# A change to a kernel

A Trainium2 kernel in Tile. Each change is traced through the code before it is run; then its result is given, and at the end why.

## The inputs

From the reference program:

~~~python
D_MODEL = 1024
BATCH = 1
SEQ = 1024
DEPTH = 2
N_A_LAYERS = DEPTH // 2
N_B_LAYERS = DEPTH - N_A_LAYERS
CHUNK = 128
A_WIDTH = 2 * D_MODEL
A_GROUPS = 8
A_GROUP_CH = A_WIDTH // A_GROUPS
HEAD_DIM = 64
N_Q_HEADS = D_MODEL // HEAD_DIM
N_KV_HEADS = 4
Q_PER_KV = N_Q_HEADS // N_KV_HEADS
B_WIDTH = N_Q_HEADS * HEAD_DIM
KV_WIDTH = N_KV_HEADS * HEAD_DIM
WINDOW = 128
BLOCK = 128
EPS = 1e-6
kernel_name = "yoco_gmlp_swa_sink_hybrid"
_drawn_inputs = setup_inputs
def setup_inputs(seed: int = 0) -> dict:
    key = jax.random.key(seed)
    ks = jax.random.split(key, 20)
    f32 = jnp.float32
    nrm = lambda k, shape, scale: jax.random.normal(k, shape, f32) * scale
    x = jax.random.normal(ks[0], (BATCH, SEQ, D_MODEL), f32)
    a_w_in = nrm(ks[1], (N_A_LAYERS, D_MODEL, 3 * A_WIDTH), D_MODEL ** -0.5)
    a_ln_g = 1.0 + nrm(ks[2], (N_A_LAYERS, A_WIDTH), 0.05)
    a_ln_b = nrm(ks[3], (N_A_LAYERS, A_WIDTH), 0.02)
    a_w_s = nrm(ks[4], (N_A_LAYERS, A_GROUPS, CHUNK, CHUNK), CHUNK ** -0.5)
    a_b_s = 1.0 + nrm(ks[5], (N_A_LAYERS, A_GROUPS, CHUNK), 0.1)
    a_w_out = nrm(ks[6], (N_A_LAYERS, A_WIDTH, D_MODEL), A_WIDTH ** -0.5)
    a_pre_g = 1.0 + nrm(ks[7], (N_A_LAYERS, D_MODEL), 0.05)
    a_post_g = 1.0 + nrm(ks[8], (N_A_LAYERS, D_MODEL), 0.05)
    kv_norm_g = 1.0 + nrm(ks[9], (D_MODEL,), 0.05)
    w_k = nrm(ks[10], (D_MODEL, KV_WIDTH), D_MODEL ** -0.5)
    w_v = nrm(ks[11], (D_MODEL, KV_WIDTH), D_MODEL ** -0.5)
    b_w_in = nrm(ks[12], (N_B_LAYERS, D_MODEL, 2 * B_WIDTH), D_MODEL ** -0.5)
    b_sinks = nrm(ks[13], (N_B_LAYERS, N_Q_HEADS), 0.5)
    b_w_out = nrm(ks[14], (N_B_LAYERS, B_WIDTH, D_MODEL), B_WIDTH ** -0.5)
    b_pre_g = 1.0 + nrm(ks[15], (N_B_LAYERS, D_MODEL), 0.05)
    b_post_g = 1.0 + nrm(ks[16], (N_B_LAYERS, D_MODEL), 0.05)
    return {"x": x, "a_w_in": a_w_in, "a_ln_g": a_ln_g, "a_ln_b": a_ln_b, "a_w_s": a_w_s,
            "a_b_s": a_b_s, "a_w_out": a_w_out, "a_pre_g": a_pre_g, "a_post_g": a_post_g,
            "kv_norm_g": kv_norm_g, "w_k": w_k, "w_v": w_v, "b_w_in": b_w_in, "b_sinks": b_sinks,
            "b_w_out": b_w_out, "b_pre_g": b_pre_g, "b_post_g": b_post_g}
def setup_inputs(seed=0):
    import zlib
    import numpy as np
    out = dict(_drawn_inputs(seed))
    spreads = {}
    factors = {'a_ln_b': 5.672}
    for name, (base, spread) in spreads.items():
        noise = np.random.default_rng([zlib.crc32(name.encode()), seed]).standard_normal(out[name].shape)
        drawn = base * np.exp(spread * noise) if base else spread * noise
        out[name] = __import__('jax').numpy.asarray(drawn.astype(out[name].dtype))
    for name, factor in factors.items():
        out[name] = (out[name] * factor).astype(out[name].dtype)
    return out
~~~

## The kernel

This version passes the check below. Parts that the changes do not touch are left out, as marked.

~~~python
from contextlib import ExitStack
import concourse.bass as bass
import concourse.tile as tile
from concourse import mybir
from concourse._compat import with_exitstack
F32 = mybir.dt.float32
F32R = mybir.dt.float32r
BF16 = mybir.dt.bfloat16
U32 = mybir.dt.uint32
AF = mybir.ActivationFunctionType
ALU = mybir.AluOpType
P = 128
D = 1024
S = 1024
TH = 512
NH = S // TH
KT = D // P
# ... lines 18 to 26 left out
def step(*gens):
    for g in gens:
        next(g, None)
def chain(*gens):
    for g in gens:
        yield from g
def drain(g):
    for _ in g:
        pass
# ... lines 36 to 55 left out
):
    nc = tc.nc
    PS = bass.MemoryType.PSUM
    big = ctx.enter_context(tc.tile_pool(name="big", bufs=1))
    const = ctx.enter_context(tc.tile_pool(name="const", bufs=1))
    wpool = ctx.enter_context(tc.tile_pool(name="wpool", bufs=2))
    st = ctx.enter_context(tc.tile_pool(name="st", bufs=2))
    psum = ctx.enter_context(tc.tile_pool(name="psum", bufs=4, space=PS))
    dram = ctx.enter_context(tc.tile_pool(name="dram", bufs=1, space=bass.MemoryType.DRAM))
    def bank(tag, name):
        return psum.tile([P, 512], F32, tag=tag, name=name)
    h1d = [[dram.tile([P, D], F32, name=f"h1d{h}_{t}") for t in range(4)] for h in range(NH)]
# ... lines 68 to 75 left out
    def raw_tile(name):
        return wpool.tile([P, 1024], F32, tag="raw", name=f"raw_{name}", bufs=3)
    def wload(src, name):
        raw = raw_tile(name)
        dst = raw if len(src.shape) == 2 else raw.rearrange("p (m c) -> p m c", m=4)
        nc.sync.dma_start(out=dst, in_=src)
        return raw
    def split(hi, lo, src):
        nc.scalar.activation(hi, src, AF.Copy)
        nc.vector.tensor_tensor(lo, src, hi.bitcast(F32), ALU.subtract)
    def split_scaled(hi, lo, src, g):
        nc.scalar.activation(hi, src, AF.Copy, scale=g)
        nc.vector.scalar_tensor_tensor(lo, src, g, hi.bitcast(F32), ALU.mult, ALU.subtract)
    class Ring:
        def __init__(self, *places):
            self.places, self.at = places, 0
        def take(self, name):
            self.at += 1
            return self.places[(self.at - 1) % len(self.places)](name)
    def pair_of(pool, t, bufs):
        return lambda name: [pool.tile([P, 1024], F32R, tag=t + e, name=f"{t}{e}_{name}", bufs=bufs)
                             for e in ("hi", "lo")]
    class Weights:
        def __init__(self):
            self.order = []
# ... lines 101 to 119 stand in the diff
                self.load(n)
                raw, kind = self.raw[n], self.order[n][1]
                if kind in self.kept:
                    self.back(n)
                    self.done.append(self.ready[n])
                    continue
                hi, lo = w_pair(f"w{n}")
                self.done.append((hi, lo))
                halves = [slice(kk * 512, kk * 512 + 512) for kk in range(2)]
                if kind[0] in "qz":
                    hv, lv, rv = (t.rearrange("p (m k c) -> p m k c", m=4, k=2) for t in (hi, lo, raw))
                    for k in range(2):
                        split_scaled(hv[:, :, k], lv[:, :, k], rv[:, :, k], gain(G_BPRE, 2 * int(kind[2:]) + k))
# ... lines 133 to 140 stand in the diff
                    nc.sync.dma_start(out=dst, in_=t.bitcast(F32))
        def get(self):
            self.split(self.at)
# ... lines 144 to 161 stand in the diff
        weights.ahead()
        return w
    def mm3(out, a_hi, a_lo, b_hi, b_lo, start, stop):
        nc.tensor.matmul(out, lhsT=a_hi, rhs=b_hi, start=start, stop=False, skip_group_check=True)
        nc.tensor.matmul(out, lhsT=a_hi, rhs=b_lo, start=False, stop=False, skip_group_check=True)
        nc.tensor.matmul(out, lhsT=a_lo, rhs=b_hi, start=False, stop=stop, skip_group_check=True)
    def pair(tag, name):
        return (big.tile([P, KT, TH], F32R, tag=tag + "a", name=name + "_hi"),
                big.tile([P, KT, TH], F32R, tag=tag + "b", name=name + "_lo"))
    def rstd(dst, ss, name, n=4):
        nc.vector.tensor_scalar(dst, ss, 1.0 / D, EPS, ALU.mult, ALU.add)
        nc.gpsimd.tensor_tensor(dst, dst, nhalf[:, :n], ALU.pow)
    def sumsq(acc, src, name):
        j = st.tile([P, src.shape[-1]], BF16, tag="junk", name=f"junk_{name}", bufs=1)
        nc.scalar.activation(j, src, AF.Square, accum_out=acc)
    def load_tok(src, name):
        t = st.tile([P, D], F32, tag="xt", name=name)
        nc.sync.dma_start(out=t, in_=src)
        return t
# ... lines 181 to 183 left out
    def add(out, a, b, op, eng=None):
        (eng or nc.vector).tensor_tensor(out, a, b, op)
    def copy(out, a):
        nc.scalar.activation(out, a, AF.Copy)
# ... lines 188 to 192 left out
        hi, lo = (t[:, 0:src.shape[-1]] for t in ring.take(name))
        split(hi, lo, src)
        return hi, lo
    def load(t, src):
        nc.sync.dma_start(out=t, in_=src)
        return t
    def sum_tile(name):
        return st.tile([P, 1024], F32, tag="xt", name=name)
    SLOT = {1: "P2a", 2: "P2b", 6: "P0a", 5: "P0b", 7: "P3a", 4: "P3b"}
    T = {}
    def t_alloc(m):
        if m in SLOT:
            t = big.tile([P, 2, HT, TH], F32R, tag=SLOT[m], name=f"T{m}")
# ... lines 206 to 212 stand in the diff
    vd = [dram.tile([NB, P, 512], F32, name=f"vd{i}") for i in range(4)]
    td = {m: dram.tile([8, P, TH], F32, name=f"td{m}") for m in range(1, 8)}
    def x_stats(h, raws):
        ss = const.tile([P, 4], F32, name=f"ssx{h}")
        for t in range(4):
            xs = load(raws.take(f"xs{h}_{t}"), xrow(h, t))
# ... lines 219 to 228 left out
            dg = st.tile([P, 2, 4, P], F32R, tag="xt", name=f"dg{h}")
# ... lines 230 to 242 left out
    uv = uv_ctx.enter_context(tc.tile_pool(name="uv", bufs=1, reuse_waits="tile"))
    def shared(i, shape, dtype, name):
        return uv.tile(shape, dtype, tag=f"shared{i}", name=name)
    def v_layer(ahead):
        vp_ctx = ExitStack()
        vp = vp_ctx.enter_context(tc.tile_pool(name="vp", bufs=1, reuse_waits="tile"))
        slots = [shared(i, [P, 4, TH], F32, f"vslot{i}") for i in range(2)]
# ... lines 250 to 322 left out
        def done(out, src, i, j, t, Q, put_off=False):
# ... lines 324 to 327 left out
        ORDER = (1, 2, 5, 6, 7, 4, 3)
        steps = [(Q, m, u) for Q in range(2) for m in ORDER for u in range(2)]
        ready = {}
# ... lines 331 to 356 left out
        ready[0] = p0
# ... lines 358 to 360 left out
        ready[1] = split_piece(pieces, r1_, "v1")
# ... lines 362 to 413 left out
                        e6 = big.tile([P, 4, TH], F32, tag="P1_3", name=f"ve6_{Q}")
# ... lines 415 to 441 left out
    def uz_layer():
        w = pair_of(wpool, "w", 2)
        def half_of(i):
            def take(name):
                t = shared(i, [P, 2, 1024], F32R, f"uzhilo{i}_{name}")
                return [t[:, 0], t[:, 1]]
            return take
        pieces = Ring(w, half_of(0), w, half_of(1))
        slots, taken = [], [0]
# ... lines 451 to 492 left out
        def product(q, m, ps, first):
            hi, lo = ops[q][m]
            for k in range(HT):
                cs = slice(k * P, (k + 1) * P)
                mm3(ps, hi[:, cs], lo[:, cs], T[m][0][:, k], T[m][1][:, k], first and k == 0, k == HT - 1)
# ... lines 498 to 545 left out
        def sums(g):
            z = grp[g][1]
            for m, d, a, b in ((5, (0, 1), (0, 1), (0, 0)), (6, (1, 1), (1, 1), (0, 1)),
                               (7, (0, 0), (1, 1), (0, 0)), (4, (1, 0), (1, 0), (1, 1))):
                add(z[d], z[a], z[b], ALU.subtract, nc.gpsimd)
                nc.sync.dma_start(out=td[m][g], in_=z[d])
# ... lines 552 to 558 left out
        yield
        prep1(0)
        yield
        prep2(0)
        yield
# ... lines 564 to 569 stand in the diff
        fetch(1)
        prev = None
        for q in range(len(quads) + 1):
            live = q < len(quads)
            if live:
# ... lines 575 to 579 left out
                copy(c[0, 0], b)
                grp[g][zz] = c
            if q > 0:
                pg, pz, pb, pcc, pc = prev
                product(q - 1, 4, pb, False)
                pc[1, 0] = slot()
# ... lines 586 to 595 stand in the diff
                scale(pc[0, 1], 1)
                if pz:
                    finish(pg, 0, 1)
                    sums(pg)
                    del grp[pg]
                else:
                    for i in range(2):
                        for j in range(2):
                            nc.scalar.activation(pc[i, j], pc[i, j], AF.Gelu_apprx_tanh)
# ... lines 605 to 614 stand in the diff
                if not last:
                    finish(g, 0, 0)
            else:
# ... lines 618 to 623 stand in the diff
                spatial(g, 1, 0)
                spatial(g, 1, 1)
            product(q, 7, b, False)
            c[1, 1] = slot()
            copy(c[1, 1], b)
# ... lines 629 to 632 left out
                if g + 1 < G:
                    group_consts(g + 1)
            if last:
# ... lines 636 to 642 stand in the diff
        return g
    def yo_alloc(tags, name):
        t = [big.tile([P, 2, D], F32, tag=f"P1_{i}", name=f"{name}_{i}") for i in tags]
        return [t[i // 2][:, i % 2] for i in range(4)]
    def load_tok(src, name):
        t = st.tile([P, D], F32, tag="xt", name=name)
        nc.sync.dma_start(out=t, in_=src)
        return t
    def evac_out(yo, ss, ps, t, gd, gp, name):
        cs = slice(gd * 512, gd * 512 + 512)
        sumsq(ss[:, gd, t:t + 1], ps, f"{name}_{gd}_{t}")
        nc.vector.tensor_tensor(yo[:, cs], ps, gp[:, cs], ALU.mult)
    def chain_a(h, yo, ss, xs=None):
# ... lines 656 to 658 left out
        s1 = const.tile([P, 4], F32, tag="s1", name=f"s1_{h}")
# ... lines 660 to 667 left out
    def norm_h1(h, n, yo, order=range(4)):
        for t in order:
            xt = st.tile([P, D], F32, tag="xt", name=f"hb{h}_{t}")
# ... lines 671 to 680 left out
    def out_layer():
        op_ctx = ExitStack()
        op = op_ctx.enter_context(tc.tile_pool(name="op", bufs=1, reuse_waits="tile"))
        gp = post_gain(a_post, "gpa")
        sch = op.tile([P, 8, TH], F32, name="scho")
        hl = [big.tile([P, 4, 1024], F32R, tag=t, name=f"ohilo{t}") for t in ("P0a", "P0b")]
        more = [big.tile([P, 4, 1024], F32, tag=t, name=f"oraw{t}") for t in ("P2a", "P2b")]
        w, raw = pair_of(wpool, "w", 2), raw_of(wpool, "raw", 3)
# ... lines 689 to 691 left out
        own = [at(more[1], i, 1) for i in range(4)]
# ... lines 693 to 731 left out
        ready = {}
# ... lines 733 to 738 left out
        sums = [0]
        yo = [None, None]
        ss = [const.tile([P, 2, 4], F32, name=f"ssa{h}") for h in range(2)]
# ... lines 742 to 755 left out
                           st.tile([P, D], F32, tag="xt", name=f"xo{t}"), xrow(0, t)) for t in range(4)]
# ... lines 757 to 807 left out
        drain(side)
# ... lines 809 to 811 left out
    for _ in range(11):
# ... lines 813 to 815 left out
    drain(uz)
    uv_ctx.close()
    wc_ctx.close()
    n0, yo, ss = out_layer()
    bp = ctx.enter_context(tc.tile_pool(name="bp", bufs=1))
# ... lines 821 to 828 left out
    kh, kl = (bp.tile([P, 2, S], F32R, tag=f"k{i}", name=f"k{i}") for i in range(2))
    bp.tile([P, 2, 1024], F32R, tag="wm", name="wm_first", bufs=1)
# ... lines 831 to 836 left out
    snk = bp.tile([P, 2, 2, 2], F32, name="snk")
    for g in range(2):
        nc.vector.tensor_scalar(snk[half[g]], sall[half[g], :, :, g].rearrange("p (a c) b -> p a b c", a=2),
                                -1.0, None, ALU.mult)
# ... lines 841 to 850 stand in the diff
                    mm3(ps[i], hi[:, i, kk], lo[:, i, kk], n[0][:, k], n[1][:, k], k == 0, k == KT - 1)
                if kq == 3:
                    if (h, which, m) == (0, 0, 4) and i > 1:
                        put_off.append((evac, m + i, ps[i]))
# ... lines 855 to 859 left out
    def by_head(t):
        return t.rearrange("p k t -> p (k t)").rearrange("p (m b g t) -> p m b g t", m=4, g=2, t=P)
    def q_phase(h, n, q, *ms):
        def evac(m, ps):
            hi, lo = (by_half(t)[:, m // 2, :, m % 2] for t in q)
            split_scaled(hi, lo, ps.rearrange("p (b r) -> p b r", r=64), qsc[:, m // 4:m // 4 + 1])
        for m in ms:
            yield from qz_four(h, 0, m, n, evac)
    def z_phase(h, n, z, m0, m1):
        def evac(m, ps):
            zt = z[m // 4][:, m % 4]
            nc.scalar.activation(zt, ps, AF.Tanh, scale=0.5)
# ... lines 872 to 903 stand in the diff
            self.id = f"{b}_{p}"
        def scores(self, gp):
            b, p, q = self.b, self.p, self.q
            if gp == 0:
                pr = bp.tile([P, 1088], F32, tag="pr", name=f"pr{self.id}", bufs=2)
                self.pr = pr = pr[:, 0:8 * (P + 1)].rearrange("p (a b) -> p a b", a=8)
                self.mx = bp.tile([P, 8], F32, tag="mx", name=f"mx{self.id}", bufs=2)
# ... lines 911 to 917 stand in the diff
            for e in range(2):
                n = 2 * b + e
                for k, (w, keys) in enumerate(((q[0], kh), (q[1], kh), (q[0], kl))):
                    keys = keys[:, p].rearrange("p (n r) -> p n r", r=64)
                    if e == 0:
                        keys = keys[:, n:n - 3:-1] if n > 2 else keys[:, n::-1]
                        at = 0
                    else:
                        keys = keys[:, max(0, n - 2):n + 1]
                        at = 192 if b > 0 else 256
# ... lines 928 to 932 left out
            for par in range(2):
# ... lines 934 to 940 left out
                    nc.vector.copy_predicated(c, mrg.bitcast(U32), neg.unsqueeze(1).broadcast_to([P, 2, P]))
                kv = 2 * p + par
                for e in range(2):
# ... lines 944 to 949 stand in the diff
        def normalise(self, gp):
            at = slice(4 * gp, 4 * gp + 4)
            dn, pv = self.dn[:, at], self.pr[:, at, 0:P]
# ... lines 953 to 958 stand in the diff
                for i in range(4):
                    nc.tensor.transpose(pt[:, i], self.pr[:, 4 * gp + i, 0:P], ident)
                heads = pc[:, 4 * gp:4 * gp + 4].rearrange("p h (e r) -> p e h r", e=2)
                nc.scalar.activation(heads, pt.rearrange("p (e c) (g r) -> p e (c g) r", e=2, g=2), AF.Copy, scale=0.5)
            if self.b > 0:
                self.pp = pp = st.tile([P, 8, P], F32, tag="xt", name=f"pp{self.id}")
                nc.gpsimd.affine_select(pp, pc, [[0, 8], [-1, P]], ALU.is_ge, 0.0, base=-1, channel_multiplier=1)
            nc.gpsimd.affine_select(pc, pc, [[0, 8], [1, P]], ALU.is_ge, 0.0, base=0, channel_multiplier=-1)
        def values(self):
# ... lines 968 to 973 left out
            if b == 0:
                first = [(slice(0, P), (self.pc, b, every), None)]
            else:
                first = [(half[0], (self.pc, b, every), (self.pp, b - 1, half[0])),
                         (half[1], (self.pp, b - 1, every), (self.pc, b, late))]
            os = [bank("s", f"o{self.id}_{i}") for i in range(len(first))]
            for which in range(1 if b == 0 else 2):
                for o, (rows, *parts) in zip(os, first):
                    w, n, ts = parts[which]
                    for par in range(2):
                        vs = slice((2 * p + par) * 64, (2 * p + par) * 64 + 64)
# ... lines 985 to 1019 stand in the diff
            lo, hi = by[i - 1] if i else 0, by[i]
# ... lines 1021 to 1046 stand in the diff
        what(*args)
        for ins in list(nc.cur_bb.bb.instructions)[start:]:
            e = str(ins.engine).split('.')[-1]
            if e in PINS or what.__name__ != "more" and e in UP:
                if e in behind:
                    tc.add_manual_dep(ins, behind[e], mybir.DependencyInfo(
                        mybir.DependencyClass.NoSync, mybir.DependencyReason.DATA), reason="held")
                behind[e] = ins.name
    def final_rstd(h, t, ss):
        er = const.tile([P, 2], F32, tag="ef", name=f"ef{h}_{t}", bufs=2)
        e, r = er[:, 0:1], er[:, 1:2]
        nc.vector.tensor_scalar(e, ss[:, 0, t:t + 1], 1.0 / D, EPS, ALU.mult, ALU.add)
# ... lines 1059 to 1228 stand in the diff
        return np.ascontiguousarray(a)
    f = np.float32
    w = i["a_w_in"][0]
# ... lines 1232 to 1238 left out
    kv = np.concatenate([i["w_k"], i["w_v"]], axis=1)
    kv = kv.reshape(4, 2, P, 512).transpose(0, 2, 1, 3).reshape(4, P, 1024)
# ... lines 1241 to 1261 left out
def kernel(**inputs):
# ... lines 1263 to 1269 left out
    for name, a in _layouts({k: _np.asarray(v) for k, v in inputs.items()}).items():
        arrays[f"in_{name}_dram"] = a
        args.append(nc.dram_tensor(f"in_{name}_dram", a.shape, _mybir.dt.from_np(a.dtype), kind="ExternalInput").ap())
    args.append(nc.dram_tensor("out_0_dram", (S, D), F32, kind="ExternalOutput").ap())
# ... lines 1274 to 1277 left out
~~~

## The check

Each version is built for the chip and then run in the instruction-level simulator with its race detector on. The run must end, and the outputs must be finite and agree with the reference within bounds. A version can fail by a data race, a semaphore race, a deadlock, NaN or inf, wrong values, a read of memory that it has not written, or a refusal by the build. The simulator fills memory that was never written with NaN and refuses most reads of bytes that still belong to an earlier tile. Tile gives a tile its slot at its first write; tiles of one tag take their slots in the order in which the code first writes them, while other ready work may be reordered; a deadlock over slots is found when the kernel is built.

## Change 1, to the kernel above

~~~diff
--- before.py
+++ after.py
@@ -101,19 +101,18 @@
             q, z = ([(wqz[i, m:m + 4, :, kq * 256:kq * 256 + 256].rearrange("m p c -> p m c"), f"{'qz'[i]}{m}{kq}")
                      for m in range(0, 8, 4) for kq in range(4)] for i in range(2))
             kv = [(wkv[kp], f"kv{kp}") for kp in range(4)]
-            self.order += q + kv + z + kv + q[:4] + z[:4] + q[4:] + z[4:]
-            for d in ([wo_b[0, u] for u in range(4)], sd[1]):
-                self.order += [(a, "o") for a in d]
-            self.kept, self.raw, self.done, self.at, self.ready = {}, {}, [], 0, {}
+            self.order += q + z[:4] + kv + z[4:] + q + z
+            self.order += [(None, f"o{m}{u}") for m in (4, 2, 5, 1, 7, 6, 3) for u in range(2)]
+            self.kept, self.raw, self.done, self.at, self.ready = dict(od), {}, [], 0, {}
         def back(self, i):
             for n in range(20 + len(self.ready), i + 1):
-                self.ready[n] = w_ring.take(f"w{n}")
+                self.ready[n] = (w_ring if n < 36 else o_ring).take(f"w{n}")
                 for t, src in zip(self.ready[n], self.kept[self.order[n][1]]):
                     nc.sync.dma_start(out=t.bitcast(F32), in_=src)
         def load(self, i):
             for n in range(len(self.raw), min(i, len(self.order) - 1) + 1):
                 src, kind = self.order[n]
-                self.raw[n] = None if 20 <= n < 40 else wload(src, f"w{n}")
+                self.raw[n] = None if n >= 20 else wload(src, f"w{n}")
         def split(self, i):
             while len(self.done) <= min(i, len(self.order) - 1):
                 n = len(self.done)
@@ -133,8 +132,6 @@
                 elif kind[:2] == "kv":
                     for kk, cs in enumerate(halves):
                         split_scaled(hi[:, cs], lo[:, cs], raw[:, cs], gain(G_KV, 2 * int(kind[2:]) + kk))
-                else:
-                    split(hi, lo, raw)
                     continue
                 self.kept[kind] = [dram.tile([P, 1024], F32, name=f"kept{n}_{i}") for i in range(2)]
                 for t, dst in zip((hi, lo), self.kept[kind]):
@@ -144,18 +141,20 @@
             self.at += 1
             return self.done[self.at - 1]
         def ahead(self):
-            self.split(self.at + (20 <= self.at < 39))
-            if 17 <= self.at < 39:
-                self.back(20 if self.at < 20 else min(self.at + 2, 39))
+            self.split(self.at + (20 <= self.at))
+            if 17 <= self.at:
+                self.back(20 if self.at < 20 else min(self.at + 2, len(self.order) - 1))
             self.load(self.at + 2)
     def gain(c, k):
         return gn[:, c + k:c + k + 1]
-    sd = [None] + [[dram.tile([P, 1024], F32, name=f"sd{i}_{u}") for u in range(2)] for i in range(1, 5)]
+    od = {f"o{m}{u}": [dram.tile([P, 1024], F32, name=f"od{m}{u}_{i}") for i in range(2)]
+          for m in range(1, 8) for u in range(2)}
     w_pair = pair_of(wpool, "w", 2)
     w_raw = lambda name: [wpool.tile([P, 1024], F32R, tag="raw", name=f"raw_{name}_{i}", bufs=3) for i in range(2)]
     w_more = lambda name: bp.tile([P, 2, 1024], F32R, tag="wm", name=f"wm_{name}", bufs=1).rearrange(
         "p i c -> i p c")
     w_ring = Ring(w_more, w_raw, w_pair, w_pair)
+    o_ring = Ring(w_more, w_pair, w_pair)
     weights = Weights()
     def wnext():
         w = weights.get()
@@ -206,7 +205,8 @@
             T[m] = (t[:, 0], t[:, 1])
         else:
             T[m] = tuple(big.tile([P, HT, TH], F32R, tag=f"P1_{i}", name=f"T{m}_{i}") for i in range(2))
-    rx = [const.tile([P, 4], F32, name=f"rx{h}") for h in range(NH)]
+    rxs = const.tile([P, NH, 4], F32, name="rx")
+    rx = [rxs[:, h] for h in range(NH)]
     r1 = [const.tile([P, 4], F32, name=f"r1_{h}") for h in range(NH)]
     mv = const.tile([P, NB, 2], F32, name="mv")
     ve = const.tile([P, NB], F32, name="ve")
@@ -564,6 +564,7 @@
         up_ctx = ExitStack()
         up = up_ctx.enter_context(tc.tile_pool(name="up", bufs=1, reuse_waits="tile"))
         more = up.tile([P, 6, TH], F32, name="uz_slots")
+        sums_b = presum(up.tile([P, 11, P], F32R, name="presum"))
         four = big.tile([P, 4, TH], F32, tag="P1_3", name="uz_slots4")
         slots += [more[:, i] for i in range(6)] + [four[:, i] for i in range(4)]
         group_consts(0)
@@ -586,10 +587,12 @@
                 add(pc[1, 0], pb, bc[:, 0], ALU.mult)
                 if pz:
                     finish(pg, 1, 0)
+            step(sums_b)
             last = q == len(quads) - 1
             if live and not last:
                 second(q, c)
                 prep1(q + 1)
+            step(sums_b)
             if q > 0:
                 product(q - 1, 3, pcc, False)
                 add(pc[0, 1], pc[0, 1], pcc, ALU.add)
@@ -605,10 +608,12 @@
                 del ops[q - 1]
             if not live:
                 break
+            step(sums_b)
             prep3(q)
             product(q, 6, b, False)
             c[0, 1] = slot()
             copy(c[0, 1], b)
+            step(sums_b)
             if zz:
                 spatial(g, 0, 0)
                 spatial(g, 0, 1)
@@ -618,6 +623,7 @@
                 normalise(g)
             cc = bank("mm", f"uc{q}")
             product(q, 5, cc, True)
+            step(sums_b)
             prep2(q + 1)
             fetch(q + 2)
             if zz:
@@ -636,7 +642,33 @@
                 second(q, c)
                 finish(g, 0, 0)
             prev = (g, zz, b, cc, c)
+            step(sums_b)
+        drain(sums_b)
         up_ctx.close()
+    def presum(t):
+        raw = [t[:, i].bitcast(F32) for i in range(7)]
+        a11, a12, a21, a22, s1, s5, s2 = raw
+        yield from range(0)
+        made = ((4, 3), (2, 6), (5, 5), (1, 4), (7, 1), (6, 2), (3, 0))
+        for n in range(16):
+            u, at = n // 8, slice(n % 8 * P, n % 8 * P + P)
+            for a, i, l in ((a21, 1, 1), (a22, 1, 0), (a11, 0, 1), (a12, 0, 0)):
+                load(a, wo_b[i, 2 * l + u][:, at])
+            yield
+            add(s1, a11, a22, ALU.add, nc.gpsimd)
+            add(s5, a11, a12, ALU.add, nc.gpsimd)
+            add(a21, a21, a11, ALU.subtract, nc.gpsimd)
+            add(a12, a12, a22, ALU.subtract, nc.gpsimd)
+            add(s2, a21, s1, ALU.add, nc.gpsimd)
+            yield
+            for part in (made[:4], made[4:]):
+                for k, (m, i) in enumerate(part):
+                    split(t[:, 7 + k], t[:, i], raw[i])
+                yield
+                for k, (m, i) in enumerate(part):
+                    for e, x in enumerate((7 + k, i)):
+                        nc.sync.dma_start(out=od[f"o{m}{u}"][e][:, at], in_=t[:, x].bitcast(F32))
+                yield
     def post_gain(src, name):
         g = const.tile([P, D], F32, tag="gpost", name=name)
         nc.sync.dma_start(out=g, in_=src.partition_broadcast(P))
@@ -841,10 +873,13 @@
     vt = big.tile([P, NB, 256], F32, tag="P1_1", name="vt")
     put_off = []
     def qz_four(h, which, m, n, evac):
-        tag = "s" if (h, which, m) in ((0, 0, 4), (0, 1, 0)) else "mm"
+        tag = "s" if (h, which, m) == (0, 0, 4) else "mm"
         ps = [bank(tag, f"qz{h}_{which}_{m + i}") for i in range(4)]
         for kq in range(4):
             hi, lo = (t.rearrange("p (m k c) -> p m k c", m=4, k=2) for t in wnext())
+            while put_off:
+                late, mm, pp = put_off.pop(0)
+                late(mm, pp)
             for i in range(4):
                 for kk in range(2):
                     k = 2 * kq + kk
@@ -872,32 +907,30 @@
             nc.vector.scalar_tensor_tensor(zt, zt, 1.0, ps, ALU.add, ALU.mult)
         for m in range(m0, m1, 4):
             yield from qz_four(h, 1, m, n, evac)
-    def kv_phase(h, n):
-        pk = [bank("mm", f"pk{h}_{i}") for i in range(2)]
-        pv = [bank("mm", f"pv{h}_{i}") for i in range(2)]
+    def kv_phase(*ns):
+        pk, pv = ([[bank(("s", "mm")[h], f"p{a}{h}_{i}") for i in range(2)] for h in range(2)] for a in "kv")
         for kp in range(4):
             hi, lo = wnext()
-            while put_off:
-                evac, m, ps = put_off.pop(0)
-                evac(m, ps)
-            for kk in range(2):
-                k = 2 * kp + kk
-                o = kk * 512
-                nh, nl = n[0][:, k], n[1][:, k]
-                for i in range(2):
-                    cs = slice(o + i * P, o + (i + 1) * P)
-                    mm3(pk[i], hi[:, cs], lo[:, cs], nh, nl, k == 0, k == KT - 1)
-                yield
-                vs = slice(o + 256, o + 512)
-                for t4 in range(4):
-                    ts_ = slice(t4 * P, (t4 + 1) * P)
-                    mm3(pv[t4 // 2][:, (t4 % 2) * 256:(t4 % 2) * 256 + 256], nh[:, ts_], nl[:, ts_],
-                        hi[:, vs], lo[:, vs], k == 0 and t4 % 2 == 0, k == KT - 1 and t4 % 2 == 1)
-                yield
-        hs = slice(h * TH, (h + 1) * TH)
-        for i in range(2):
-            split(kh[:, i, hs], kl[:, i, hs], pk[i])
-            nc.vector.tensor_copy(vt[:, h * 4 + 2 * i:h * 4 + 2 * i + 2].rearrange("p a b -> p (a b)"), pv[i])
+            for h, n in enumerate(ns):
+                for kk in range(2):
+                    k = 2 * kp + kk
+                    o = kk * 512
+                    nh, nl = n[0][:, k], n[1][:, k]
+                    for i in range(2):
+                        cs = slice(o + i * P, o + (i + 1) * P)
+                        mm3(pk[h][i], hi[:, cs], lo[:, cs], nh, nl, k == 0, k == KT - 1)
+                    yield
+                    vs = slice(o + 256, o + 512)
+                    for t4 in range(4):
+                        ts_ = slice(t4 * P, (t4 + 1) * P)
+                        mm3(pv[h][t4 // 2][:, (t4 % 2) * 256:(t4 % 2) * 256 + 256], nh[:, ts_], nl[:, ts_],
+                            hi[:, vs], lo[:, vs], k == 0 and t4 % 2 == 0, k == KT - 1 and t4 % 2 == 1)
+                    yield
+        for h in range(2):
+            hs = slice(h * TH, (h + 1) * TH)
+            for i in range(2):
+                split(kh[:, i, hs], kl[:, i, hs], pk[h][i])
+                nc.vector.tensor_copy(vt[:, h * 4 + 2 * i:h * 4 + 2 * i + 2].rearrange("p a b -> p (a b)"), pv[h][i])
     class Unit:
         def __init__(self, b, p, q, z):
             self.b, self.p, self.q, self.z = b, p, q, z
@@ -911,7 +944,7 @@
                 self.dn = bp.tile([P, 8], F32, tag="dn", name=f"dn{self.id}", bufs=2)
                 nc.vector.tensor_copy(pr[:, :, P].rearrange("p (a e c) -> p a e c", a=2, e=2),
                                       snk[:, p].unsqueeze(2).broadcast_to([P, 2, 2, 2]))
-            pr, mx, dn = self.pr, self.mx, self.dn
+            pr, mx = self.pr, self.mx
             pss = []
             for par in range(2):
                 pss.append(bank("s", f"s{self.id}_{gp}{par}"))
@@ -944,6 +977,8 @@
                     i = 4 * gp + 2 * e + par
                     nc.vector.tensor_tensor_reduce(pr[:, i, 0:P], c[:, e], bias[:, gp, e], -(4.0 ** -kv),
                                                    snk[:, p, gp, par:par + 1], ALU.add, ALU.min, mx[:, i:i + 1])
+        def exps(self, gp):
+            pr, mx, dn = self.pr, self.mx, self.dn
             for i in range(4 * gp, 4 * gp + 4):
                 nc.scalar.activation(pr[:, i], pr[:, i], AF.Exp, bias=mx[:, i:i + 1], scale=-1.0,
                                      accum_out=dn[:, i:i + 1])
@@ -953,6 +988,8 @@
             nc.vector.reciprocal(dn, dn)
             nc.vector.tensor_tensor(pv, pv, dn.unsqueeze(2).broadcast_to([P, 4, P]), ALU.mult)
         def transposes(self):
+            if self.b > 3 and self.p == 1:
+                self.d = y_again(1, self.b % 4)
             self.pc = pc = st.tile([P, 8, P], F32, tag="xt", name=f"pc{self.id}")
             for gp in range(2):
                 pt = bank("s", f"pt{self.id}_{gp}").rearrange("p (a b) -> p a b", a=4)
@@ -985,35 +1022,36 @@
                         out = o.rearrange("p (a g t) -> p a g t", a=2, g=2)[half[par], :, :, ts]
                         nc.tensor.matmul(out, lhsT=vt[rows, n, vs], rhs=heads(w, rows, par, ts),
                                          start=which == 0, stop=b == 0 or which == 1, skip_group_check=True)
-            o = os[0]
-            if b > 0:
+            self.os, self.yt = os, yt
+            if len(os) > 1:
                 o = self.pc[:, 0:4].rearrange("p a t -> p (a t)")
                 nc.scalar.activation(o, os[0], AF.Copy)
+        def gate(self):
+            b, p, q, z, os, yt = self.b, self.p, self.q, self.z, self.os, self.yt
+            o = os[0]
+            if len(os) > 1:
+                o = self.pc[:, 0:4].rearrange("p a t -> p (a t)")
                 nc.vector.tensor_tensor(o, os[1], o, ALU.add)
-            nc.vector.tensor_tensor(yt, o.rearrange("p (a b) -> p a b", a=4), yt, ALU.mult)
+            nc.vector.tensor_tensor(
+                yt, o.rearrange("p (a b) -> p a b", a=4), yt, ALU.mult)
             t = b % 4
-            def put(y, k, src):
-                hi, lo = (by_head(w)[:, 2 * k:2 * k + 2, t] for w in y)
-                split(hi, lo, src.rearrange("p (m g t) -> p m g t", m=2, g=2))
-            def mixed(a):
-                return a.rearrange("p (a t) -> p a t", t=P)
             if b < 4:
-                hi, lo = (by_head(w)[:, 2 * p:2 * p + 2, t] for w in q)
-                split(hi, lo, yt.rearrange("p (m g) t -> p m g t", m=2))
                 nc.sync.dma_start(out=yd[p][t].rearrange("p (a t) -> p a t", a=4), in_=yt)
+                if p == 1:
+                    self.put(1, yt)
+                    self.d = z[0][:, :, (b % 4) * P:(b % 4 + 1) * P]
+                    add(self.d, self.d, yt, ALU.subtract, nc.gpsimd)
             elif p == 0:
-                d = y_again(0, t)
-                add(mixed(d), yt, mixed(d), ALU.subtract, nc.gpsimd)
-                put(q, 0, d)
+                self.put(0, yt)
             else:
-                hi, lo = (by_head(w)[:, 2:4, t] for w in q)
-                split(hi, lo, yt.rearrange("p (m g) t -> p m g t", m=2))
-                e = z[0][:, :, bs_]
-                eng = nc.gpsimd if t < 3 else nc.vector
-                add(e, yt, e, ALU.subtract, eng)
-                add(yt, e, mixed(y_again(0, t)), ALU.add, eng)
-                hi, lo = (by_head(w)[:, 0:2, t] for w in q0)
-                split(hi, lo, yt.rearrange("p (m g) t -> p m g t", m=2))
+                d = self.d = self.d.rearrange("p (a t) -> p a t", t=P)
+                add(d, d, yt, ALU.add, nc.gpsimd if t < 3 else nc.vector)
+        def put(self, k, src):
+            hi, lo = (by_head(w)[:, 2 * k:2 * k + 2, self.b % 4] for w in self.q)
+            split(hi, lo, src.rearrange("p (m g) t -> p m g t", m=2))
+        def post(self):
+            if self.p == 1:
+                self.put(self.b // 4, self.d)
     def attn(units, fill, by):
         taken = [0, 0]
         def more(i, k):
@@ -1021,26 +1059,25 @@
             while taken[1] < lo + (hi - lo) * (k + 1) // 4:
                 taken[1] += 1
                 step(fill)
-        for i in range(len(units) + 2):
-            live, mid, old = i < len(units), 0 <= i - 1 < len(units), 0 <= i - 2
+        LAG = {**dict(t=1, v=2, g=2, p=2), **lags}
+        for i in range(len(units) + max(LAG.values())):
             f = iter(range(4))
-            for what in ORDER:
+            for what in ORDER if i < len(units) else "tvgpFFFF":
                 if what == "F":
                     held(more, i, next(f))
-                elif what == "0" and live:
-                    held(units[i].scores, 0)
-                elif what == "1" and live:
-                    held(units[i].scores, 1)
-                elif what == "v" and old:
-                    held(units[i - 2].values)
-                elif what == "t" and mid:
-                    held(units[i - 1].transposes)
-                elif what == "n" and live:
-                    held(units[i].normalise, 0)
-                elif what == "m" and live:
-                    held(units[i].normalise, 1)
-    PINS, UP = (), ("DVE", "Activation")
-    ORDER = "0F1FvtnmFF"
+                    continue
+                n = i - LAG.get(what, 0)
+                if 0 <= n < len(units):
+                    u = units[n]
+                    call = {"0": (u.scores, 0), "1": (u.scores, 1), "a": (u.exps, 0), "b": (u.exps, 1),
+                            "n": (u.normalise, 0), "m": (u.normalise, 1), "t": (u.transposes,), "v": (u.values,),
+                            "g": (u.gate,), "p": (u.post,)}[what]
+                    held(*call)
+    PINS, UP = ("DVE", "Activation"), ("DVE", "Activation")
+    ORDER = "0Fa1FbvgptnmFF"
+    lags = {}
+    BY = [6, 12, 19, 25, 32, 38, 45, 51, 57, 64, 71, 78, 85, 92, 99, 106, 112, 120]
+    SUMS = [(1, 0, 0, 2, 17), (1, 1, 4, 6, 18), (1, 2, 8, 10, 19), (1, 3, 12, 14, 20), (7, 0, 16, 18, 21), (7, 1, 19, 21, 24), (7, 2, 22, 24, 26), (7, 3, 25, 27, 29)]
     behind = {}
     def held(what, *args):
         start = len(nc.cur_bb.bb.instructions)
@@ -1059,170 +1096,162 @@
         nc.vector.tensor_scalar(r, ss[:, 1, t:t + 1], 1.0 / D, e, ALU.mult, ALU.add)
         nc.gpsimd.tensor_tensor(r, r, nhalf[:, 0:1], ALU.pow)
         return r
-    def final(h, t, yo, ss, r=None):
-        r = final_rstd(h, t, ss) if r is None else r
-        xt = load_tok(h1d[h][t], f"hf{h}_{t}")
+    def final(h, t, yo, r, xt):
         for i in range(2):
             cs = slice(i * 512, i * 512 + 512)
             nc.vector.scalar_tensor_tensor(yo[i], yo[i], r, xt[:, cs], ALU.mult, ALU.add)
             (nc.scalar if (h, t, i) == (1, 3, 1) else nc.sync).dma_start(
                 out=out[h * TH + t * P:h * TH + (t + 1) * P, cs], in_=yo[i])
     yd = [[dram.tile([P, 512], F32, name=f"yd{p}_{t}") for t in range(4)] for p in range(2)]
-    c11d = [dram.tile([P, 512], F32, name=f"c11d{t}") for t in range(4)]
     again = {}
     def y_again(p, t):
         r = raw_tile(f"y{p}_{t}_{len(again)}")
         again[len(again)] = r
         load(r[:, 0:512], yd[p][t])
         return r[:, 0:512]
-    def presum():
-        for u in range(2):
-            for j in range(2):
-                cs = slice(j * 512, j * 512 + 512)
-                two = [bp.tile([P, 1088], F32, tag="pr", name=f"presum{u}{j}{i}", bufs=2) for i in range(2)]
-                a11, a21, a22, a12 = (two[i][:, k * 512:k * 512 + 512] for i in range(2) for k in range(2))
-                for t, (gd, cp) in ((a21, (1, u)), (a22, (1, 2 + u)), (a11, (0, u)), (a12, (0, 2 + u))):
-                    load(t, wo_b[gd, cp][:, cs])
-                yield from range(4)
-                made = ((1, a22, a21, a22, ALU.add), (3, a21, a11, a21, ALU.subtract),
-                        (2, a11, a22, a11, ALU.subtract), (4, a12, a12, a11, ALU.subtract))
-                for i, t, l, r, op in made:
-                    add(t, l, r, op, nc.gpsimd)
-                    yield
-                yield from range(3)
-                for i, t, *_ in made:
-                    nc.sync.dma_start(out=sd[i][u][:, cs], in_=t)
-                yield from range(7)
     class Out:
         def __init__(self, q0, q1, gp, z):
-            self.q0, self.q1, self.gp, self.z = q0, q1, gp, z
+            self.q0, self.q1, self.z = q0, q1, z
+            self.gp = [gp[:, i * 512:i * 512 + 512] for i in range(2)]
             self.ss = [const.tile([P, 2, 4], F32, name=f"ssb{h}") for h in range(2)]
-        def weights(self, srcs, dst, name):
-            out = []
+        def of(self, q, k):
+            return lambda t, m: [by_head(w)[:, 2 * k + m // 2, t, m % 2] for w in q]
+        def product(self, ps, y, first, last, after):
             for u in range(2):
-                raw = wload(srcs[u], f"{name}{u}")
-                hi, lo = dst(u)
-                split(hi, lo, raw)
-                out.append((hi, lo))
-            return out
-        def ring(self, srcs, name):
-            return self.weights(srcs, lambda u: w_pair(f"{name}{u}"), name)
-        def mm(self, ps, y, k, t, m, w, start, stop):
-            hi, lo = w[m // 2]
-            cs = slice(m % 2 * 512, m % 2 * 512 + 512)
-            a = [by_head(x)[:, 2 * k + m // 2, t, m % 2] for x in y]
-            mm3(ps, a[0], a[1], hi[:, cs], lo[:, cs], start, stop)
-        def wide(self, ps, y, k, first, last):
-            w = [None, None]
-            for m in range(4):
-                if m % 2 == 0:
-                    w[m // 2] = wnext()
+                hi, lo = wnext()
                 for t in range(4):
-                    self.mm(ps[t], y, k, t, m, w, first and m == 0, last and m == 3)
-                    if t == 1:
-                        yield
+                    for m in range(2):
+                        cs = slice(m * 512, m * 512 + 512)
+                        a = y(t, 2 * u + m)
+                        mm3(ps[t], a[0], a[1], hi[:, cs], lo[:, cs], first and u + m == 0, last and u + m == 2)
+                    if u == 1:
+                        after(t, ps[t])
+                    yield
+        def square(self, h, i, t, src):
+            j = st.tile([P, 512], BF16, tag="junk", name=f"junk_b{h}{i}{t}", bufs=1)
+            nc.scalar.activation(j, src, AF.Square, accum_out=self.ss[h][:, i, t:t + 1])
+        def sums(self, plan):
+            todo = {}
+            for m, t, *at in plan:
+                for what in range(3):
+                    todo.setdefault(at[what], []).append((what, m, t))
+            raw = {}
+            for at in range(max(todo) + 1):
+                for what, m, t in todo.get(at, ()):
+                    if what == 0:
+                        raw[m, t] = y_again(m == 1, t)
+                    elif what == 1:
+                        d = self.s1[t] if m == 1 else raw[m, t]
+                        mix = [a.rearrange("p (a t) -> p a t", t=P) for a in (d, raw[m, t])]
+                        add(mix[0], mix[1], self.z[0][:, :, t * P:(t + 1) * P], ALU.add, nc.gpsimd)
+                        raw[m, t] = d
+                    else:
+                        if m not in self.o:
+                            self.o[m] = big.tile([P, 2, 4, 4, P], F32R, tag={1: "P0a", 7: "P0b"}[m], name=f"o{m}")
+                        split(*(self.o[m][:, e, t].rearrange("p m t -> p (m t)") for e in range(2)), raw[m, t])
                 yield
         def early(self):
-            q0, q1, gp, ss = self.q0, self.q1, self.gp, self.ss
-            both = big.tile([P, 2, 4, 512], F32, tag="P2a", name="m15")
-            self.m1, self.m5 = ([both[:, i, t] for t in range(4)] for i in range(2))
-            ps = [bank("mm", f"oc{t}") for t in range(4)]
-            yield from self.wide(ps, q0, 0, True, True)
-            for t in range(4):
-                copy(self.m1[t], ps[t])
-            yield from self.wide(ps, q0, 1, False, True)
-            for t in range(4):
-                sumsq(ss[0][:, 0, t:t + 1], ps[t], f"c11_{t}")
-                r = raw_tile(f"c11_{t}")[:, 0:512]
-                nc.vector.tensor_tensor(r, ps[t], gp[:, 0:512], ALU.mult)
-                nc.sync.dma_start(out=c11d[t], in_=r)
-            ps = [bank("mm", f"od{t}") for t in range(4)]
-            yield from self.wide(ps, q1, 0, True, True)
-            for t in range(4):
-                copy(self.m5[t], ps[t])
-        def late_weights(self):
-            s2 = big.tile([P, 2, 2, 1024], F32R, tag="P2b", name="s2")
-            self.w6 = self.weights(sd[2], lambda u: (s2[:, u, 0], s2[:, u, 1]), "s2")
+            gp = self.gp
+            self.rest, self.o = [], {}
+            m4, (n2, c21), (m5, self.s1) = (
+                [big.tile([P, 2 if n else 1, 4, 512], F32, tag=tag, name=f"sum{n}")[:, i] for i in range(2 if n else 1)]
+                for n, tag in enumerate(("P1_3", "P2a", "P2b")))
+            m4, n2, c21, m5, self.s1 = ([a[:, t] for t in range(4)] for a in (m4[0], n2, c21, m5, self.s1))
+            self.n2, self.m5 = n2, m5
+            def sum_operand(m):
+                return lambda t, k: [self.o[m][:, e, t, k] for e in range(2)]
+            def after2(t, p):
+                self.square(0, 1, t, p)
+                add(n2[t], m4[t], p, ALU.subtract)
+                add(c21[t], p, gp[1], ALU.mult)
+            def after5(t, p):
+                copy(m5[t], p)
+                add(m4[t], m4[t], p, ALU.subtract)
+            def after7(t, p):
+                c = m4[t]
+                add(c, c, p, ALU.add)
+                self.square(0, 0, t, c)
+                add(c, c, gp[0], ALU.mult, nc.gpsimd)
+                self.rest.append((0, t, [c, c21[t]], final_rstd(0, t, self.ss[0]),
+                                  load(raw_tile(f"hf0_{t}"), h1d[0][t])))
+                if t:
+                    final(*self.rest.pop(0))
+            def products():
+                ps = [bank("mm", f"oc{t}") for t in range(4)]
+                yield from self.product(ps, self.of(self.q0, 0), True, True, lambda t, p: copy(m4[t], p))
+                yield from self.product(ps, self.of(self.q0, 1), False, True, after2)
+                ps = [bank("mm", f"od{t}") for t in range(4)]
+                yield from self.product(ps, self.of(self.q1, 0), True, True, after5)
+                ps = [bank("mm", f"oe{t}") for t in range(4)]
+                yield from self.product(ps, sum_operand(1), True, True,
+                                        lambda t, p: add(n2[t], n2[t], p, ALU.add))
+                yield from self.product(ps, sum_operand(7), False, True, after7)
+            sums = self.sums(SUMS)
+            for _ in products():
+                step(sums)
+                yield
         def late(self):
-            q0, q1, gp, ss = self.q0, self.q1, self.gp, self.ss
-            m1, m5 = self.m1, self.m5
-            w7 = self.ring(sd[3], "s3")
-            t7, t6 = self.z
-            def operand(y, k, t, src):
-                hi, lo = (by_head(w)[:, 2 * k:2 * k + 2, t] for w in y)
-                split(hi, lo, src.rearrange("p (m g) t -> p m g t", m=2))
-            ps = [bank("mm", f"oe{t}") for t in range(4)]
+            gp, n2, m5, q1 = self.gp, self.n2, self.m5, self.q1
+            ps = [bank("s", f"of{t}") for t in range(4)]
+            xt = []
+            def after6(t, p):
+                add(n2[t], n2[t], p, ALU.add)
+            for k, _ in enumerate(self.product(ps, self.of(q1, 1), True, True, after6)):
+                if 0 < k < 5:
+                    k -= 1
+                    e, y = (w[:, :, k * P:(k + 1) * P] for w in self.z)
+                    add(e, y, e, ALU.subtract, nc.gpsimd)
+                    hi, lo = (by_head(w)[:, 0:2, k] for w in q1)
+                    split(hi, lo, e.rearrange("p (m g) t -> p m g t", m=2))
+                elif k == 0:
+                    final(*self.rest.pop(0))
+                elif k < 7:
+                    xt += [load(st.tile([P, D], F32, tag="xt", name=f"hf1_{k}"), h1d[1][k - 5])]
+            ps = [bank("mm", f"og{t}") for t in range(4)]
+            xt += [load(raw_tile(f"hf1_{t}"), h1d[1][t]) for t in (2, 3)]
+            w = [wnext() for _ in range(2)]
+            y = self.of(q1, 0)
             for t in range(4):
                 for m in range(4):
-                    self.mm(ps[t], q0, 0, t, m, self.w6, m == 0, m == 3)
-                operand(q0, 1, t, t7[:, :, t * P:(t + 1) * P])
-                add(m1[t], m1[t], ps[t], ALU.add)
-                add(m5[t], m5[t], m1[t], ALU.add, nc.gpsimd)
-            kt = [bp.tile([P, 2, S], F32R, tag=f"k{i}", name=f"a22_{i}") for i in range(2)]
-            w4 = self.weights([wo_b[1, 2 + u] for u in range(2)], lambda u: (kt[0][:, u], kt[1][:, u]), "a22")
-            ps = [bank("s", f"of{t}") for t in range(4)]
-            right = slice(512, 1024)
-            yo = yo_alloc((1, 3), "yb1")
-            for t in range(4):
-                for m in range(4):
-                    self.mm(ps[t], q0, 1, t, m, w7, m == 0, m == 3)
-                d = y_again(1, t).rearrange("p (a t) -> p a t", t=P)
-                add(d, d, t6[:, :, t * P:(t + 1) * P], ALU.subtract, nc.gpsimd)
-                operand(q1, 0, t, d)
-                c = yo[t][:, right]
-                add(c, m5[t], ps[t], ALU.add)
-                sumsq(ss[1][:, 1, t:t + 1], c, f"c22_{t}")
-                add(c, c, gp[:, right], ALU.mult, nc.gpsimd)
-            s4 = big.tile([P, 2, 2, 1024], F32R, tag="P2b", name="s4")
-            w3 = self.weights(sd[4], lambda u: (s4[:, u, 0], s4[:, u, 1]), "s4")
-            for t in range(4):
-                for m in range(4):
-                    self.mm(ps[t], q1, 0, t, m, w4, False, m == 3)
-                c = m1[t]
-                add(c, c, ps[t], ALU.add)
-                sumsq(ss[0][:, 1, t:t + 1], c, f"c21_{t}")
-                add(c, c, gp[:, right], ALU.mult, nc.gpsimd)
-                r = load(raw_tile(f"c11b_{t}")[:, 0:512], c11d[t])
-                final(0, t, [r, c], ss[0])
-            ps = [bank("mm", f"og{t}") for t in range(4)]
-            for t in range(4):
-                for m in range(4):
-                    self.mm(ps[t], q1, 1, t, m, w3, m == 0, m == 3)
-                c = yo[t][:, 0:512]
-                add(c, m5[t], ps[t], ALU.add)
-                sumsq(ss[1][:, 0, t:t + 1], c, f"c12_{t}")
-                add(c, c, gp[:, 0:512], ALU.mult)
-                final(1, t, [c, yo[t][:, right]], ss[1])
+                    hi, lo = w[m // 2]
+                    cs = slice(m % 2 * 512, m % 2 * 512 + 512)
+                    a = y(t, m)
+                    mm3(ps[t], a[0], a[1], hi[:, cs], lo[:, cs], m == 0, m == 3)
+                for i, c in enumerate((m5[t], n2[t])):
+                    add(c, c, ps[t], ALU.add)
+                    self.square(1, i, t, c)
+                c = m5[t]
+                add(c, c, gp[0], ALU.mult, nc.gpsimd if t < 3 else nc.vector)
+                r = final_rstd(1, t, self.ss[1])
+                c = n2[t]
+                add(c, c, gp[1], ALU.mult, nc.gpsimd)
+                self.rest.append((1, t, [m5[t], n2[t]], r, xt[t]))
+                if t:
+                    final(*self.rest.pop(0))
+            final(*self.rest.pop(0))
     side = chain_a(1, yo, ss)
     q0 = pair("P0", "q0")
     main = q_phase(0, n0, q0, 0, 4)
-    sums = presum()
     step(main, main)
     for _ in main:
         step(side)
-        step(sums)
     drain(side)
     gp = post_gain(b_post, "gpb")
     n1 = pair("P2", "n1")
     side = norm_h1(1, n1, yo, (2, 3, 0, 1))
     z0, z1 = ([big.tile([P, 4, TH], F32, tag=f"P1_{2 * i}", name=f"z{h}_{i}") for i in range(2)]
               for h in range(NH))
-    for _ in kv_phase(0, n0):
+    for _ in z_phase(0, n0, z0, 0, 4):
         step(side)
-        step(sums)
     drain(side)
-    for _ in z_phase(0, n0, z0, 0, 8):
-        step(sums)
-    drain(sums)
+    drain(kv_phase(n0, n1))
     q1 = pair("P3", "q1")
     last = Out(q0, q1, gp, z1)
-    fill = chain(kv_phase(1, n1), q_phase(1, n1, q1, 0), z_phase(1, n1, z1, 0, 4), q_phase(1, n1, q1, 4),
-                 z_phase(1, n1, z1, 4, 8), last.early())
+    fill = chain(z_phase(0, n0, z0, 4, 8), q_phase(1, n1, q1, 0, 4), z_phase(1, n1, z1, 0, 8), last.early())
     units = [Unit(4 * h + b, p, q, z) for h, q, z in ((0, q0, z0), (1, q1, z1)) for p in range(2) for b in range(4)]
-    attn(units, fill, [int(88 * (i + 1) / 14) for i in range(14)] + [92, 96, 100, 104])
-    drain(fill)
-    last.late_weights()
-    last.late()
+    attn(units, fill, BY)
+    held(drain, fill)
+    held(last.late)
 def _layouts(i):
     import numpy as np
     def c(a):
~~~

### Trace

1. Hunks in order.
 - Weights: new `order` (q, z[:4], kv, z[4:], q, z, 14 `o` entries), `kept = dict(od)`, `back` picks `o_ring` from n = 36, no raw loads for n >= 20, the kv branch now ends in `continue`.
 - `sd` becomes `od` (28 DRAM tiles). `o_ring` is added (tags wm, whi/wlo). `rx` becomes slices of one tile.
 - uz_layer: `presum` with an 11x128 F32R tile in pool `up`, stepped six times a trip.
 - `qz_four`: bank tag, and `put_off` popped there. `kv_phase` takes both halves (4 s and 4 mm banks).
 - Unit: exps, gate, put and post are split out, with `y_again` in transposes. attn: LAG, a tail order, and pins on DVE/Activation for `more` too.
 - Out and the main sequence: rewritten in seven products.

2. Does the weight order match consumption? The lengths are 8+4+4+4 = 20, then 8 to 28, 8 to 36, 14 to 50. The consumers are q_phase(0) 8, z_phase(0,0,4) 4, kv 4, z_phase(0,4,8) 4, q_phase(1) 8, z_phase(1) 8, then products 4,2,5,1,7 in `early` and 6,3 in `late`, two each. All 50 agree. For n >= 20 every kind is in `kept`: q and z kinds were stored at n < 20, o kinds come from `od`. The `continue` sits at the kv branch's indentation, so only kv skips storing, and kv is used once. `raw[n]` None is never read.

3. Does `o_ring` recycle a slot too early? It has 3 places, and `ahead` calls `back(at + 2)`. After get(36), at = 37 and back(39) wants the single wm slot before 36's matmuls are written in code. The first write of 39 is a DMA, which no pin holds; 36's matmuls need only 36. The DMA waits for the release and PE goes on. The pairs behave alike (40 after 37). No cycle.

4. The algebra. `presum` loads a21 = wo_b[1,2+u] = B22, a22 = B12, a11 = B21, a12 = B11. It makes s1 = B21+B12, s5 = B21+B11, a21 = B22-B21, a12 = B11-B12, s2 = B22+B12. `made` maps o4 = B12, o2 = B22+B12, o5 = B11+B21, o1 = B12+B21, o7 = B11-B12, o6 = B22-B21, o3 = B21. Operands: q0 slot 0 = y00-y01 (post), q0 slot 1 = y01, q1 slot 0 = y10, q1 slot 1 = y01+y11, sum 1 = y01+y10, sum 7 = y00+y10, and in `late` y11-y10.
 P4+P2 = y00B12+y01B22, the top right. P4-P5+P1+P7 = y00B11+y01B21, the top left. P1-P2+P6+P3 = y10B12+y11B22, and P5+P3 = y10B11+y11B21. All four are right, and `n2 = m4 - p` is -P2 as needed.

5. Presum timing: 16 pieces of 6 yields make 96; 16 full trips of 6 steps also make 96, and `drain(sums_b)` precedes `up_ctx.close()`. `split(t[:, 7 + k], t[:, i], raw[i])` writes lo over its own source only after hi exists, elementwise. The second part reuses slices 7 to 9 after their DMAs, which Tile tracks. GpSimd touches SBUF only. The pool grows by 5632 bytes; the total cannot be formed from the printed lines.

6. PSUM. The put-off evacuations of q m = 4 hold two s banks; they are popped at the first `wnext` of z_phase(0). kv_phase then takes 4 s and 4 mm banks, the allocation's 8. The second sum reuses the same bank with start false after a DVE read; the Trainium skill's PSUM page allows a synchronised read in the middle of a group, and Tile places the wait.

7. Do z0 and z1, sharing tags P1_0 and P1_2, collide under the pins? The yield lines of `qz_four` are left out; 16 yields per call give 80 before `early` plus 5x8 = 120, equal to BY's last entry. z1[0]'s first write is then step 61. At i = 9, F targets are 58, 60, 62, 64, and v, g, p of unit 7 (last user of z0[0], through `self.d`) stand before the third F. So z0 is finished first. q1 is complete at step 48, before unit 8 at i = 8 (51 taken).

8. `early` index k is step 81+k. P4 and P2 read q0 at 0..15; o1 is first written in P0a at 17 and o7 in P0b at 21. P1 reads o1 from 24 (last split at 20), P7 reads o7 from 32 (last split 29). z1[0] block 3 is gated at i = 13; the sum uses it at index 14, i = 14. P5 reads q1 slot 0 from index 16, after all p = 0 gates. n1 in P2 is last read at step 80.

9. Raw tag, 3 slots. At i = 15, F0 loads m7t1: y13, m7t0, m7t1 make 3. Index 21 frees m7t0, post 13 frees y13, unit 14 takes one, t2 makes 3; t1 is freed, t3 makes 3. At i = 16 the tail begins with t, so unit 15's `y_again` is a fourth. Its first write is an unpinned DMA, and post 14 or the t2 split frees a slot without needing it.

10. The tail `"tvgpFFFF"` puts transposes(15) before values(14), and xt has 2 slots, both held by pc14 and pp14. pc15's first write is a pinned Activation copy, ahead of values(14)'s copy into pc14. Is that a deadlock? pp14's last readers are the PE matmuls of values(14), and PE is not in PINS. Their banks come after pt15_0 and pt15_1 in tag s: 2+2 = 4, with the score banks already drained. So those matmuls run, pp14 is released, and pc15 takes its slot. The copy and gate of unit 14 follow and free pc14, whose slot pp15 takes through a GpSimd write that is unpinned. The chain ends, with no slot to spare.

11. `late`: `rest` holds one entry on entry, popped at k = 0. k = 1..4 write z blocks 0..3 and q1 slot 0 while P6 reads slot 1. xt gets two st tiles and two raw tiles, in t order. `ef` with bufs 2 covers the two pending rstd values. Each `ss` column is written before `final_rstd`.

12. Weighing. Values, weight order and first writes agree. The riskiest new access is pc15's write at i = 16, closed by the unpinned matmuls `nc.tensor.matmul(out, lhsT=vt[rows, n, vs], rhs=heads(...))` that release pp14. What remains is space in `up` and the unseen lines. The forecast is a pass.

Verdict before the run: it passes the check (chance of passing: 80 in 100).

### Result

The version deadlocked.

~~~text
DeadlockException: Deadlock detected!
Tile raw_yFalse_1_7_8646 (needed by I-8647, InstDMACopy from kernel.py::196) is waiting for a slot of tag 'raw' of pool 'wpool' (bufs=3); all of that tag's slots are held by raw_y1_0_2_8391, raw_y1_1_5_8548, raw_yFalse_0_6_8594.
Tile whi_w43_8584 (needed by I-8586, InstDMACopy from kernel.py::111) is waiting for a slot of tag 'whi' of pool 'wpool' (bufs=2); all of that tag's slots are held by whi_w40_8289, whi_w41_8413.
Tile wlo_w43_8585 (needed by I-8587, InstDMACopy from kernel.py::111) is waiting for a slot of tag 'wlo' of pool 'wpool' (bufs=2); all of that tag's slots are held by wlo_w40_8290, wlo_w41_8414.
Tile sum1_8213 (needed by I-8480, InstTensorTensor from kernel.py::184) is waiting for a slot of tag 'P2a' of pool 'big' (bufs=1); all of that tag's slots are held by sum1_8212.
Tile pt5_1_0_8551 (needed by I-8552, InstMatmult from kernel.py::997) is waiting for a slot of tag 's' of pool 'psum' (bufs=4); all of that tag's slots are held by o4_1_0_8532, o4_1_1_8533, s6_1_10_8487, s6_1_11_8488.
Tile od0_8580 (needed by I-8588, InstMatmult from kernel.py::164) is waiting for a slot of tag 'mm' of pool 'psum' (bufs=4); all of that tag's slots are held by oc0_8216, oc1_8217, oc2_8218, oc3_8219.
Tile wm_w45_8762 (needed by I-8763, InstDMACopy from kernel.py::111) is waiting for a slot of tag 'wm' of pool 'bp' (bufs=1); all of that tag's slots are held by wm_w42_8468.
If the tiles on a line above must be live at the same time, raise bufs= for their tag or give some of them another tag.
  line 1303, in kernel: with _tile.TileContext(nc) as tc:
~~~

## Trying a fix

The message says that one `sum1` tile, 8213, waits for the only slot of tag `P2a`, held by `sum1_8212`. In `early`, the inner comprehension calls `big.tile(...)` anew for each `i`, so `n2` and `c21` are two full tiles of a tag with bufs=1, each using one half. `after2` first writes `n2[0]`, then `c21[0]`. That second write needs the first tile released, but later products and `late` still use `n2`. DVE work is pinned, so gates and splits behind the write stop too; the waits on `raw`, `s`, `mm`, `whi`, `wlo` and `wm` fit that stop. `sum2` repeats the slip for `m5` and `self.s1` in `P2b`. The change added both. A repair can allocate once per tag and slice twice, as the declared shape intends; more bufs would waste space.

~~~diff
--- before.py
+++ after.py
@@ -1155,6 +1155,7 @@
             self.rest, self.o = [], {}
             m4, (n2, c21), (m5, self.s1) = (
-                [big.tile([P, 2 if n else 1, 4, 512], F32, tag=tag, name=f"sum{n}")[:, i] for i in range(2 if n else 1)]
-                for n, tag in enumerate(("P1_3", "P2a", "P2b")))
+                [a[:, i] for i in range(2 if n else 1)]
+                for n, a in enumerate([big.tile([P, 2 if n else 1, 4, 512], F32, tag=tag, name=f"sum{n}")
+                                       for n, tag in enumerate(("P1_3", "P2a", "P2b"))]))
             m4, n2, c21, m5, self.s1 = ([a[:, t] for t in range(4)] for a in (m4[0], n2, c21, m5, self.s1))
             self.n2, self.m5 = n2, m5
~~~

`n2` and `c21` now share one live tile, as do `m5` and `self.s1`, so `c21[0]` needs no second slot. Each doubled tile is 16 KiB per partition, the size of `n1`'s tiles, so no tag grows. The remaining risk is a deadlock hidden behind this one: at i = 16 the tags `xt`, `raw` and `s` are full, and `pc15` depends on unpinned matmuls releasing `pp14`. The recount finds that chain closing, so a pass is likelier. Chance of passing: 77 in 100.

The patched version passed the check.

The pass confirms that one allocation per tag cures the fault, with every product and sum of the change kept and no order added. The same edit mends `P2b`, though no run tested either half alone. The full rings at i = 16 that the forecast feared did not deadlock the build. The patched version was not run on a chip. No overlap is given up, and the printed code shows no third place to mend.

## Why change 1 failed

The rule is Tile's: tiles of one tag share its `bufs` slots, each call of `pool.tile` makes a tile of its own, and a slot comes free only after the last use of the tile that holds it. Two views with overlapping lives therefore need either one tile or two slots.

Before the change, `early` kept to this: `both = big.tile([P, 2, 4, 512], F32, tag="P2a", name="m15")` was called once and then sliced into `m1` and `m5`.

On a chip. The build stops while the instructions are being ordered, so no program exists and nothing reaches a chip.

The trace in hindsight. The forecast of a pass was wrong. Step 8 followed indices through `early` and the tiles in `P0a` and `P0b`, but never opened the allocation of `m4`, `n2`, `c21`, `m5` and `s1`. Counting `big.tile` calls would have shown 1, 2 and 2, against one slot each. Step 12's "first writes agree" is false: `c21` has no slot at its first write.

The twin in `P2b` could be found by order alone. `s1` is first written at index 2 of `early`. `after5` writes `m5[0]` at index 20, in code before the index-20 split that still reads `s1[3]`. Both are Activation work under `PINS`, so a second cycle is likely there (not run by itself). The patched version has neither.

Steps 9 and 10 tested the `raw` and `xt` rings as if work on DVE and Activation kept moving, which it does only once these allocations are right.

To carry over. When a change builds several views in a comprehension, count how often the allocation call itself runs per tag and compare that with `bufs`. Where the calls outnumber the slots, check that an earlier tile's last use does not wait, through data or through a pinned order, for a later tile's first write.
